# Transformer trunk layer with modulated norms, three mixing branches and gated FFN

A Trainium2 kernel in Tile, and a series of changes to it. Each change is traced through the code, then its result is given.

The kernel computes one layer on 256 tokens: modulated norms, three mixing branches, an output projection with residual, and an FFN. Weights arrive by DMA in raw rooms (four `raw` slots plus the tags in `rooms["extra"]`), ScalarE and VectorE split them into `hi` and `lo` halves, and `mm3` adds three TensorE products into PSUM banks. From the second FFN block on, `paired` computes two column blocks together from sums of the left operand and from weight differences kept in the `places` tags. Tags of the pool `slot` have one slot each, `scr` has three, and `raw`, `whi`, `wlo`, `acc` and `misc` have four. Tile orders everything by tracked accesses and slot releases, with a few explicit `issue_after` edges.

## The inputs

The reference program's inputs, by name, type and shape:

~~~text
x: float32 [1, 256, 2048]
c: float32 [1, 2048]
w_ada: float32 [1, 2048, 12288]
b_ada: float32 [1, 12288]
norm1_gain: float32 [1, 2048]
norm2_gain: float32 [1, 2048]
w_in: float32 [1, 2048, 13840]
sb_q_gain: float32 [1, 128]
sb_k_gain: float32 [1, 128]
dil_q_gain: float32 [1, 128]
dil_k_gain: float32 [1, 128]
w_gla_a: float32 [1, 16, 512]
b_gla_a: float32 [1, 512]
gla_out_gain: float32 [1, 256]
w_br_sb: float32 [1, 768, 2048]
w_br_dil: float32 [1, 256, 2048]
w_br_gla: float32 [1, 1024, 2048]
w_out: float32 [1, 2048, 2048]
w_ffn_in: float32 [1, 2048, 11264]
w_ffn_out: float32 [1, 5632, 2048]
~~~

## The kernel

This version passes the check below. Parts that the changes do not touch are left out, as marked.

~~~python
from contextlib import ExitStack, contextmanager, nullcontext
import numpy as np
import concourse.bass as bass
import concourse.tile as tile
from concourse import mybir
from concourse.masks import make_identity
from concourse._compat import with_exitstack
F32 = mybir.dt.float32
F32R = mybir.dt.float32r
U8 = mybir.dt.uint8
AF = mybir.ActivationFunctionType
ALU = mybir.AluOpType
AX = mybir.AxisListType
P = 128
T = 256
NT = T // P
D = 2048
KC = D // P
DFF = 5632
NB = 512
EPS = 1e-6
COL_A = 7680
COL_G = 7696
N_SB = 6
N_DIL = 6
N_GLA = 4
SEG_SHIFT1, SEG_SCALE1, SEG_GATE1, SEG_SHIFT2, SEG_SCALE2, SEG_GATE2 = range(6)
RATE_IN, RATE_MID, RATE_FFN = 0.8, 0.6, 0.4
DEFER = 4
AHEAD = 4000
WARM = (22, 43, 10, 3)
FIN = 13
GROUPS = ((0, 3), (3, 7), (7, 11), (11, 16))
PIECES = ((0, 3), (3, 4), (7, 4), (11, 2), (13, 3))
GLA_LEVELS = (1, 2, 4, 8, 16, 32, 64)
NFF = 11
RANK = 16
ROW_N1, ROW_N2, ROW_SBQ, ROW_SBK, ROW_DILQ, ROW_DILK, ROW_GB, ROW_GG = 16, 32, 48, 49, 50, 51, 52, 56
def shape_constants():
# ... lines 40 to 46 left out
    for window, dil in ((128, 1), (512, 4), (2048, 16)):
        ok = (delta >= 0) & (delta % dil == 0) & (delta <= window)
        dist.append(np.where(ok, delta, 1e30).astype(np.float32))
    dist = np.stack(dist, axis=1)
    masks = []
    for lv in GLA_LEVELS:
        seg = (i[:, None] // (2 * lv)) == (i[None, :] // (2 * lv))
        masks.append(seg & ((i[:, None] // lv) % 2 == 0) & ((i[None, :] // lv) % 2 == 1))
    masks.append(i[:, None] == i[None, :])
    masks = np.stack(masks, axis=1).astype(np.float32)
    return {"k_low": low, "k_causal": causal, "k_dist": dist, "k_lvl": masks}
@with_exitstack
def trunk(ctx: ExitStack, tc: tile.TileContext, I, out):
    nc = tc.nc
    const = ctx.enter_context(tc.tile_pool(name="const", bufs=1))
    slot = ctx.enter_context(tc.tile_pool(name="slot", bufs=1))
    wp = ctx.enter_context(tc.tile_pool(name="wp", bufs=4))
    sp = ctx.enter_context(tc.tile_pool(name="sp", bufs=3))
    psa = ctx.enter_context(tc.tile_pool(name="psa", bufs=4, space=bass.MemoryType.PSUM))
    psm = ctx.enter_context(tc.tile_pool(name="psm", bufs=4, space=bass.MemoryType.PSUM))
    far = ctx.enter_context(tc.tile_pool(name="far", bufs=1, space=bass.MemoryType.DRAM))
    uid = [0]
    def nm(base):
        uid[0] += 1
        return f"{base}_{uid[0]}"
    def S(tag, shape, dtype=F32):
        return slot.tile(shape, dtype, tag=tag, name=nm(tag))
    def small(shape, dtype=F32, bufs=8):
        return sp.tile(shape, dtype, tag="tiny", name=nm("tiny"), bufs=bufs)
    def scr(shape, dtype=F32):
        return sp.tile(shape, dtype, tag="scr", name=nm("scr"))
    def acc_bank(shape=None):
        return psa.tile(shape or [P, NB], F32, tag="acc", name=nm("acc"))
    def misc_bank(shape):
        return psm.tile(shape, F32, tag="misc", name=nm("misc"))
    @contextmanager
    def prio(offset=AHEAD):
        with tc.high_priority(offset=offset):
            start = tc.cur_priority
            yield
            n = tc.cur_priority - start
        tc.cur_priority += n
    state = {"rate": 0.0}
    bg = []
    after = []
    later = []
    def tick(n):
        state["due"] = state.get("due", 0.0) + n
        while state["due"] >= 1.0:
            state["due"] -= 1.0
            for work in (bg, after):
                if work and next(work[0], "end") == "end":
                    work.pop(0)
    def flush():
        while bg or after:
            tick(1)
    def load_weights(src, k0, k1, b, w=NB, spare=(), ahead=True):
        parts = []
        step = (2 * NB) // w
        with prio() if ahead else nullcontext():
            for ka in range(k0, k1, step):
                n = min(step, k1 - ka)
                raw = raw_tile(src, ka, b, n)
                i = len(spare) - (k1 - ka)
                if i >= 0:
                    hi = S(spare[i], [P, step, w], F32R)
                    lo = S(spare[i + 1], [P, step, w], F32R)
                else:
                    hi, lo = halves_room()
                with tc.issue_after(state["casts_after"]) if "casts_after" in state else nullcontext():
                    halve(hi[:, :n, :], lo[:, :n, :], raw[:, :n, :])
                parts += [(hi[:, i, :], lo[:, i, :]) for i in range(n)]
        return parts
    rooms = {"extra": (), "n": 0}
    def raw_tile(src, ka, b, n=2):
        i = rooms["n"] % (4 + len(rooms["extra"]))
        rooms["n"] += 1
        if i < 4:
            raw = wp.tile([P, 2, NB], F32, tag="raw", name=nm("raw"))
        else:
            raw = S(rooms["extra"][i - 4], [P, 2, NB])
        nc.sync.dma_start(raw[:, :n, :], src[b][:, ka : ka + n, :])
        return raw
    def halves_room():
        return [wp.tile([P, 2, NB], F32R, tag=tag, name=nm(tag), bufs=4) for tag in ("whi", "wlo")]
    def halve(hi, lo, raw):
        nc.scalar.copy(hi, raw)
        state["split"] = in_order(lo, raw, hi.bitcast(F32), op=ALU.subtract)
    def in_order(*args, **kw):
        with tc.issue_after(state["split"].ins) if "ordered" in state else nullcontext():
            return nc.vector.tensor_tensor(*args, **kw)
    def mm3(ps, lh, ll, rh, rl, start, stop, seeded=False):
        nc.tensor.matmul(ps, lh, rh, start=start, stop=False, skip_group_check=seeded)
        nc.tensor.matmul(ps, lh, rl, start=False, stop=False, skip_group_check=seeded)
        state["mm"] = nc.tensor.matmul(ps, ll, rh, start=False, stop=stop, skip_group_check=seeded)
    def block(pss, act, src, k0, k1, b, base=0, w=None, tiles=range(NT), go_on=False, more=False, seeded=False, steps={}):
        if w is None:
            w = load_weights(src, k0, k1, b)
        for k in range(k0, k1):
            if (k - k0) % 2 == 0 and tiles[-1] == NT - 1:
                tick(state["rate"])
            if k - k0 == DEFER and later:
                with tc.issue_after(state["mm"].ins), prio():
                    later.pop()()
            if k in steps:
                with tc.issue_after(state["mm"].ins), prio(2 * AHEAD):
                    steps[k]()
            wh, wl = w[k - k0]
            for t in tiles:
                h, l = act(base + k, t)
                mm3(pss[t], h, l, wh, wl, k == k0 and not go_on, k == k1 - 1 and not more, seeded)
    def split_from_psum(hi, lo, ps):
        nc.scalar.copy(hi, ps)
        nc.vector.tensor_tensor(lo, ps, hi.bitcast(F32), op=ALU.subtract)
    ident = const.tile([P, P], F32, name="ident")
    make_identity(nc, ident)
    made = next(i for i in reversed(nc.cur_bb.bb.instructions) if i.engine == mybir.EngineType.Pool)
    eps_c = const.tile([P, 3], F32, name="eps_c")
    nc.vector.memset(eps_c[:, 2:3], 1.0)
    ones_r = const.tile([P, P], F32R, name="ones_r")
    nc.vector.tensor_copy(ones_r, eps_c[:, 2:3].to_broadcast([P, P]))
    ones = ones_r.bitcast(F32)
    nc.vector.memset(eps_c[:, 0:1], EPS)
    nc.vector.memset(eps_c[:, 1:2], 1.5)
    nc.scalar.preload_act_table_set("natural_log_exp_and_others")
    first = prio(40000)
    first.__enter__()
    def by_chunk(name):
        return I[name].rearrange("o (k p) -> (o k) p", p=P)
    crow = S("H7", [P, P])
    nc.sync.dma_start(crow[0:KC, :], by_chunk("c"))
    c_ps = misc_bank([P, KC])
    c_turn = nc.tensor.transpose(c_ps, crow[:KC, :], ident[:KC, :KC])
    csil = const.tile([P, KC], F32, name="csil")
    ctmp = small([P, KC])
    nc.scalar.activation(ctmp, c_ps, AF.Exp, scale=-1.0)
    nc.vector.tensor_scalar(ctmp, ctmp, 1.0, None, op0=ALU.add)
    nc.vector.reciprocal(ctmp, ctmp)
    nc.vector.tensor_mul(csil, ctmp, c_ps)
    first.__exit__(None, None, None)
    rows = S("H6", [P, P])
    brow = S("H5", [P, P])
    vec = const.tile([P, 58], F32, name="vec")
    bada = const.tile([P, 96], F32, name="bada")
    def load_vectors():
        nc.sync.dma_start(rows[16:32, :], by_chunk("norm1_gain"))
        nc.sync.dma_start(brow[0:96, :], by_chunk("b_ada"))
        nc.sync.dma_start(rows[32:48, :], by_chunk("norm2_gain"))
        with tc.issue_after(made):
            for r, name in (
                (ROW_SBQ, "sb_q_gain"),
# ... lines 198 to 200 left out
            ):
                nc.gpsimd.dma_start(rows[r : r + 1, :], I[name])
            nc.gpsimd.dma_start(rows[ROW_GB : ROW_GB + 4, :], by_chunk("b_gla_a"))
            nc.gpsimd.dma_start(rows[ROW_GG : ROW_GG + 2, :], by_chunk("gla_out_gain"))
            nc.gpsimd.dma_start(rows[0:16, :], by_chunk("c"))
    def turn_vectors():
        cols_ps = misc_bank([P, 64])
        nc.tensor.transpose(cols_ps[:, :58], rows[:58, :], ident[:58, :58])
        nc.scalar.copy(vec, cols_ps[:, :58])
        bada_ps = misc_bank([P, 96])
        state["row_turn"] = nc.tensor.transpose(bada_ps, brow[:96, :], ident[:96, :96])
        nc.scalar.copy(bada, bada_ps)
    def rsqrt_parts(ss, inv_n, shape):
        v = small(shape)
        nc.vector.tensor_scalar(v, ss, inv_n, EPS, op0=ALU.mult, op1=ALU.add)
        y = small(shape)
        nc.scalar.activation(y, v, AF.Ln)
        nc.scalar.activation(y, y, AF.Exp, scale=-0.5)
        z = small(shape)
        nc.vector.scalar_tensor_tensor(z, y, y, v, op0=ALU.mult, op1=ALU.mult)
        nc.vector.tensor_scalar(z, z, -0.5, 1.5, op0=ALU.mult, op1=ALU.add)
        return y, z
    def rsqrt(ss, inv_n, shape):
        v = small(shape)
        nc.vector.tensor_scalar(v, ss, inv_n, EPS, op0=ALU.mult, op1=ALU.add)
        y = small(shape)
        nc.scalar.activation(y, v, AF.Ln)
        nc.scalar.activation(y, y, AF.Exp, scale=-0.5)
        z = small(shape)
        nc.vector.tensor_mul(z, y, y)
        nc.vector.tensor_mul(z, z, v)
        nc.vector.tensor_scalar(z, z, -0.5, 1.5, op0=ALU.mult, op1=ALU.add)
        nc.vector.tensor_mul(y, y, z)
        return y
    w_ada = I["ada_rest"]
    def ada_mac(acc, raw, k):
        c = csil[:, k : k + 1]
        if k == 0:
            nc.vector.tensor_scalar(acc, raw, c, None, op0=ALU.mult)
        else:
            nc.vector.scalar_tensor_tensor(acc, raw, c, acc, op0=ALU.mult, op1=ALU.add)
    ADA_TAGS = ("T4", "T5", "OS0", "OS1", "OS2", "OD")
    mod1 = const.tile([P, 2, KC], F32, name="mod1")
    def ada_group(k0, k1, tags=ADA_TAGS, between=None):
        n = k1 - k0
        sh, sc = mod1[:, 0, k0:k1], mod1[:, 1, k0:k1]
        count = 0
        pieces = -(-n // 4)
        for i in range(pieces):
            a = k0 + n * i // pieces
            m = k0 + n * (i + 1) // pieces - a
            w = m * P
            acc = S("ada", [P, 2, w])
            for k in range(KC):
                with prio():
                    raw = S(tags[count % len(tags)], [P, 2, w])
                    nc.sync.dma_start(raw, I[f"ada_{a}_{m}"][k])
                    with tc.issue_after(state["macs_after"]) if "macs_after" in state else nullcontext():
                        ada_mac(acc, raw, k)
                count += 1
# ... lines 261 to 273 left out
    def column_sum(ps, acc):
        return nc.tensor.matmul(ps, acc, ones[:, 0:1], start=True, stop=True)
    def turned_sums(dst, acc, behind=None):
        n = dst.shape[1]
        ps = misc_bank([P, n, P])
        for i in range(n):
            with tc.issue_after(behind) if behind is not None else nullcontext():
                nc.tensor.transpose(ps[:, i, :], acc[:, i * P : (i + 1) * P], ident)
        nc.vector.reduce_sum(dst, ps, axis=AX.X)
    def finish_columns(ps, dst, seg, k0, gain_row=None):
        n = dst.shape[1]
        o = seg * KC + k0
        nc.vector.tensor_tensor(dst, ps, bada[:, o : o + n], op=ALU.add)
        if gain_row is not None:
            g = vec[:, gain_row + k0 : gain_row + k0 + n]
            state["finish"] = nc.vector.scalar_tensor_tensor(dst, dst, 1.0, g, op0=ALU.add, op1=ALU.mult)
    ring = {"tags": ("AR0", "AR1"), "n": 0}
    def araw(shape, dtype=F32):
        ring["n"] += 1
        return S(ring["tags"][ring["n"] % len(ring["tags"])], shape, dtype)
    macs = []
    def mac():
        acc, j, k, raw, done = macs.pop(0)
        with tc.issue_after(state["split"].ins):
            ada_mac(acc[j], raw, k)
        if done is not None:
            after.append(done)
    def ada_segment_steps(acc, seg, done):
        for k in range(KC):
            for j in range(2):
                while len(macs) >= len(ring["tags"]):
                    mac()
                raw = araw([P, 2 * NB])
                c0 = (seg - 2) * D + j * 2 * NB
                with prio():
                    nc.sync.dma_start(raw, w_ada[k * P : (k + 1) * P, c0 : c0 + 2 * NB])
                macs.append((acc, j, k, raw, done if (k, j) == (KC - 1, 1) else None))
                yield
    def last_macs():
        while macs:
            mac()
            yield
    xT = [S(f"T{j}", [P, 4, T]) for j in range(4)]
    xin = [S(f"A{9 + j}", [P, 2, NB]) for j in range(4)]
    def load_x():
        for t in range(NT):
            for hf in range(2):
                nc.sync.dma_start(
                    xin[2 * t + hf].rearrange("p a b -> p (a b)"),
                    I["x"][t * P : (t + 1) * P, hf * 2 * NB : (hf + 1) * 2 * NB],
                )
# ... lines 325 to 353 left out
    def keep_warm(n):
        ps = acc_bank()
        for _ in range(n):
            state["warm"] = nc.tensor.matmul(ps, ones_r, wide, start=True, stop=True)
    wide = S("H2", [P, NB], F32R)
    nc.vector.tensor_copy(wide, ones[:, 0:1].to_broadcast([P, NB]))
    hT = ([S(f"H{j}", [P, 4, T], F32R) for j in range(4)], [S(f"H{4 + j}", [P, 4, T], F32R) for j in range(4)])
    def make_h(k, sh, sc, early=False):
        src = xT[k // 4][:, k % 4, :]
        hf = scr([P, T])
        hi = hT[0][k // 4][:, k % 4, :]
        done = nc.scalar.activation(hi, src, AF.Identity, bias=sh, scale=sc)
        state.setdefault("h_first", done)
        state["h_hi"] = done
        if early:
            nc.vector.tensor_scalar(hf, src, sc, sh, op0=ALU.mult, op1=ALU.add)
        else:
            nc.scalar.activation(hf, src, AF.Identity, bias=sh, scale=sc)
        state["h_lo"] = nc.vector.tensor_tensor(hT[1][k // 4][:, k % 4, :], hf, hi.bitcast(F32), op=ALU.subtract)
    def h_at(k, t):
        c = slice(t * P, (t + 1) * P)
        return hT[0][k // 4][:, k % 4, c], hT[1][k // 4][:, k % 4, c]
    w_in = I["w_in"]
    A = [None] * 13
# ... lines 378 to 380 left out
    LAST = len(GROUPS) - 1
    def proj_block(g, b, w=None, carry=False):
        k0, k1 = GROUPS[g]
        go_on = bool(carried)
# ... lines 385 to 405 left out
    def h_group(g):
        k0, k1 = GROUPS[g]
        sh, sc = gains[g]
        for k in range(k0, k1):
            make_h(k, sh[:, k - k0 : k - k0 + 1], sc[:, k - k0 : k - k0 + 1], g == 0)
# ... lines 411 to 416 left out
        def load(ks):
            for k in ks:
                raw = S(tags[k % len(tags)], [P, 2, w])
                nc.sync.dma_start(raw, I[f"ada_{k0}_{n}"][k])
                raws.append(raw)
# ... lines 422 to 441 left out
        def last_mac(q):
            return ada_mac(acc[:, :, chunk(q)], raws[KC - 1][:, :, chunk(q)], KC - 1)
# ... lines 444 to 477 left out
    qg_sb = const.tile([P, 2], F32, name="qgains")
# ... lines 479 to 510 left out
    def head(c, t):
        return A[c // 4][:, t, (c % 4) * P : (c % 4 + 1) * P]
    def head2(c):
        return A[c // 4][:, :, (c % 4) * P : (c % 4 + 1) * P]
    def heads(b):
        return A[b].rearrange("p t (h d) -> p t h d", d=P)
# ... lines 517 to 536 left out
    def qk_turn(parts, behind=None):
        for b, h0, h1, gain in parts:
            for h in range(h0, h1, 2):
                ps = misc_bank([P, NT, 2, P])
                for t in range(NT):
                    for i in range(2):
                        with tc.issue_after(behind) if behind is not None else nullcontext():
                            nc.tensor.transpose(ps[:, t, i, :], heads(b)[:, t, h + i, :], ident)
                nc.scalar.activation(heads(b)[:, :, h : h + 2, :], ps, AF.Copy, scale=gain(h))
# ... lines 546 to 556 left out
        def on_diagonal(x):
            d = x.rearrange("p (b c) -> p b c", c=P)[:, 0:3:2, :]
            nc.vector.tensor_mul(d, d, both)
# ... lines 560 to 644 left out
        def at(x, h, t):
            return x[:, h * T + t * P : h * T + (t + 1) * P]
        def scatter_diagonal():
            for t in range(NT):
                ps = misc_bank([P, N_GLA, P])
                for h in range(N_GLA):
                    nc.tensor.matmul(ps[:, h, :], at(kT, h, t), at(qT, h, t), start=True, stop=True)
                nc.vector.copy_predicated(
                    sc_same[:, t * N_GLA : (t + 1) * N_GLA, :],
                    lvl[:, len(GLA_LEVELS), :].unsqueeze(1).to_broadcast([P, N_GLA, P]), ps
                )
# ... lines 656 to 694 left out
        def vh(h, t):
            return A[11 + h // 2][:, t, (h % 2) * T : (h % 2 + 1) * T]
# ... lines 697 to 717 left out
    def dilated():
        qk_turn(dil_parts, state["mm"].ins)
        prob = [S(f"T{j}", [P, 2, W3]) for j in range(3)]
        mx = const.tile([P, NT, N_DIL], F32, name="dmax")
        sm = const.tile([P, NT, N_DIL], F32, name="dsum")
# ... lines 723 to 741 left out
        G = lambda x, g: x[:, :, 2 * g : 2 * g + 2]
# ... lines 743 to 752 left out
    def mixture_rows(prob, sm, lse, den, spans):
        G = lambda x, g: x[:, :, 2 * g : 2 * g + 2]
        coef = const.tile([P, NT, N_DIL], F32, name="dcoef")
        for g in range(3):
            nc.vector.tensor_mul(G(coef, g), G(sm, g), den)
        nc.vector.reciprocal(coef, coef)
        nc.vector.tensor_mul(coef, coef, lse)
        for h in range(N_DIL):
            p = prob[h // 2][:, h % 2, :]
            for t, (a, b) in enumerate(spans):
                nc.vector.tensor_scalar(p[:, a:b], p[:, a:b], coef[:, t, h : h + 1], None, op0=ALU.mult)
# ... lines 764 to 782 left out
    def columns(seg, acc):
        for _ in range(4):
            yield
        v = const.tile([P, KC], F32, name=nm("mod2"))
        for i in range(0, KC, 4):
            turned_sums(v[:, i : i + 4], acc[:, i * P : (i + 4) * P], state["mm"].ins)
            yield
        finish_columns(v, v, seg, 0, ROW_N2 if seg == SEG_SCALE2 else None)
        mod2[seg] = v
# ... lines 792 to 815 left out
    def halves(acc):
        return [acc[:, : 2 * NB], acc[:, 2 * NB :]]
    def background():
        for seg in (SEG_SHIFT2, SEG_GATE1, SEG_SCALE2):
            if seg == SEG_GATE1:
                acc = [S(f"T{4 + j}", [P, 2 * NB]) for j in range(2)]
                yield from ada_segment_steps(acc, seg, rows_of("gate1", seg, acc))
            else:
                acc = S("ada", [P, D])
                yield from ada_segment_steps(halves(acc), seg, columns(seg, acc))
        yield from last_macs()
# ... lines 827 to 854 left out
    def gate_block(n, br):
        pss = [acc_bank() for _ in range(NT)]
        block(pss, h_at, w_in, 0, KC, 15 + 4 * br + n)
        g = S(gtags[n % 2][br], [P, NT, NB])
        with prio():
            for t in range(NT):
                if n == 0:
                    nc.scalar.copy(g[:, t, :], pss[t])
                else:
                    nc.scalar.activation(g[:, t, :], pss[t], AF.Sigmoid)
        gates[n, br] = g
# ... lines 866 to 882 left out
    for j in range(2):
        hi = S(gtag[0][j], [P, 4, T], F32R)
        lo = S(gtag[1][j], [P, 4, T], F32R)
        for t in range(NT):
            o = og[t].rearrange("p h d -> p (h d)")
            ps = misc_bank([P, 4, P])
            for i in range(4):
                c = 4 * j + i
                nc.tensor.transpose(ps[:, i, :], o[:, c * P : (c + 1) * P], ident)
            for par in range(2):
                gcol = vec[:, ROW_GG + par : ROW_GG + par + 1]
                src = ps[:, par:4:2, :]
                dh = hi[:, par:4:2, t * P : (t + 1) * P]
                dl = lo[:, par:4:2, t * P : (t + 1) * P]
                nc.scalar.activation(dh, src, AF.Copy, scale=gcol)
                nc.vector.scalar_tensor_tensor(dl, src, gcol, dh.bitcast(F32), op0=ALU.mult, op1=ALU.subtract)
        ogT[0].append(hi)
        ogT[1].append(lo)
    def sb_at(k, t):
        c = slice(t * P, (t + 1) * P)
        return sb_hi[k // 2][:, k % 2, c], sb_lo[k // 2][:, k % 2, c]
    def dil_at(k, t):
        c = slice(t * P, (t + 1) * P)
        return od[:, 0, k, c], od[:, 1, k, c]
    def gla_at(k, t):
        c = slice(t * P, (t + 1) * P)
        return ogT[0][k // 4][:, k % 4, c], ogT[1][k // 4][:, k % 4, c]
    ytags = (("A9", "A10"), ("A0", "A1"), ("T1", "T2"), ("A5", "A6"))
    yT = []
    def transpose_split(src, hi, lo, t):
        ps = misc_bank([P, 4, P])
        for i in range(4):
            nc.tensor.transpose(ps[:, i, :], src[:, i * P : (i + 1) * P], ident)
        c = slice(t * P, (t + 1) * P)
        split_from_psum(hi[:, :, c], lo[:, :, c], ps)
    def y_block(n):
        y = S("T3", [P, NT, NB])
        for br, (src, kc, act) in enumerate(
            ((I["w_br_sb"], 6, sb_at), (I["w_br_dil"], 2, dil_at), (I["w_br_gla"], 8, gla_at))
        ):
            pss = [misc_bank([P, NB]) if br == 1 else acc_bank() for _ in range(NT)]
            block(pss, act, src, 0, kc, n)
            with prio():
                for t in range(NT):
                    g = gates[n, br][:, t, :]
# ... lines 928 to 933 left out
        lo = S(ytags[n][1], [P, 4, T], F32R)
        def turn():
            for t in range(NT):
                transpose_split(y[:, t, :], hi, lo, t)
        later.append(turn)
        yT.append((hi, lo))
    for br in range(3):
        gate_block(1, br)
# ... lines 942 to 949 left out
    tc.keep_in_program_order(nc.scalar.preload_act_table_set("natural_log_exp_and_others"))
    def y_at(k, t):
        c = slice(t * P, (t + 1) * P)
        return yT[k // 4][0][:, k % 4, c], yT[k // 4][1][:, k % 4, c]
    while "gate1" not in state:
        tick(1)
    gate1 = state["gate1"]
    x2 = []
    x2ss = const.tile([P, NT, 4], F32, name="x2ss")
    def residual(n, t, ps):
        xr = x2[n][:, t, :]
        tmp = scr([P, NB])
        nc.vector.tensor_mul(tmp, gate1[n], ps)
        nc.vector.tensor_add(xr, xr, tmp)
        junk = scr([P, NB])
        nc.scalar.activation(junk, xr, AF.Square, accum_out=x2ss[:, t, n : n + 1])
        nc.sync.dma_start(x2_far[:, n, t], xr)
    x2_far = far.tile([P, 4, NT, NB], F32, name="x2_far")
    def turn_x2(n, t):
        ps = misc_bank([P, 4, P])
        for i in range(4):
            nc.tensor.transpose(ps[:, i, :], x2[n][:, t, i * P : (i + 1) * P], ident)
        return ps
    def keep_turned(n):
        for t in range(NT):
            nc.scalar.copy(turned[n][:, :, t * P : (t + 1) * P], turn_x2(n, t))
    def norm2_steps(t):
        ss = small([P, 1])
        nc.vector.reduce_sum(ss, x2ss[:, t, :], axis=AX.X)
        r, r2 = rsqrt_parts(ss, 1.0 / D, [P, 1])
        diag = scr([P, P])
        nc.vector.tensor_scalar(diag, ident, r, r2, op0=ALU.mult, op1=ALU.mult)
        c = slice(t * P, (t + 1) * P)
        got = {}
        def turn():
            got["last"] = turn_x2(3, t)
        def norm():
            ps = misc_bank([P, P])
            nc.tensor.matmul(ps, ones, diag, start=True, stop=True)
            rows = scr([P, P])
            nc.scalar.copy(rows, ps)
            for j in range(KC // 4):
                xs, hf = scr([P, 4, P]), scr([P, 4, P])
                src = turned[j][:, :, c] if j < 3 else got["last"]
                nc.vector.tensor_tensor(xs, src, rows.unsqueeze(1).to_broadcast([P, 4, P]), op=ALU.mult)
                for i in range(4):
                    k = 4 * j + i
                    if i % 2:
                        nc.vector.tensor_scalar(
                            hf[:, i, :], xs[:, i, :], sc2[:, k : k + 1], sh2[:, k : k + 1], op0=ALU.mult, op1=ALU.add
                        )
                    else:
                        nc.scalar.activation(
                            hf[:, i, :], xs[:, i, :], AF.Identity, bias=sh2[:, k : k + 1], scale=sc2[:, k : k + 1]
                        )
                hi = h2[0][j][:, :, c]
                nc.scalar.copy(hi, hf)
                nc.vector.tensor_tensor(h2[1][j][:, :, c], hf, hi.bitcast(F32), op=ALU.subtract)
        return {4: turn, 9: norm}
    h2 = ([S(f"H{j}", [P, 4, T], F32R) for j in range(4)], [S(f"H{4 + j}", [P, 4, T], F32R) for j in range(4)])
    turned = [S(f"A{13 + n}", [P, 4, T]) for n in range(3)]
    for n in range(4):
        xr = S(("A2", "A3", "A4", "A8")[n], [P, NT, NB])
        nc.sync.dma_start(xr, I["x"][:, n * NB : (n + 1) * NB].rearrange("(t p) c -> p t c", p=P))
        x2.append(xr)
    for n in range(3):
        pss = [acc_bank() for _ in range(NT)]
        block(pss, y_at, I["w_out"], 0, KC, n)
        with prio():
            for t in range(NT):
                residual(n, t, pss[t])
        later.append(lambda n=n: keep_turned(n))
    w = load_weights(I["w_out"], 0, KC, 3, spare=("T0", "T3", "OS0", "OS1", "OS2", "OD", "A7", "A11"))
    flush()
    sh2, sc2 = mod2[SEG_SHIFT2], mod2[SEG_SCALE2]
    steps = {8: later.pop()}
    for t in range(NT):
        ps = acc_bank()
        block({t: ps}, y_at, None, 0, KC, 0, w=w, tiles=(t,), steps=steps)
        with prio(2 * AHEAD):
            residual(3, t, ps)
            steps = norm2_steps(t)
    def h2_at(k, t):
        c = slice(t * P, (t + 1) * P)
        return h2[0][k // 4][:, k % 4, c], h2[1][k // 4][:, k % 4, c]
    ftags = ["A0", "A1", "A5", "A6", "A7", "A9", "A10", "A11", "A12", "T0", "T1", "T2", "T3", "T4", "T5",
             "OS0", "OS1", "OS2", "OD", "KD", "H0", "H1"]
    w_ff = I["w_ffn_in"]
    def gate2_bg():
        acc = halves(S("ada", [P, D]))
        yield from ada_segment_steps(acc, SEG_GATE2, rows_of("gate2", SEG_GATE2, acc))
        yield from last_macs()
    state["rate"] = RATE_FFN
    ring["tags"] = ("AR0", "AR1", "KC")
    act = []
    act_sums = []
    LATE = {8: ("KC", "AR0"), 9: ("AR1", "A15")}
    def left_sums(tags, scratch, xh, xl):
        hi, lo = (S(tag, [P, 4, 2, P], F32R) for tag in tags)
        full, raw = S(scratch[0], [P, 4, T]), S(scratch[1], [P, 4, 2, P])
        nc.vector.tensor_tensor(full, xh.bitcast(F32), xl.bitcast(F32), op=ALU.add)
        (a0, a1), (b0, b1) = ([full[:, c : c + 2, t * P : (t + 1) * P] for t in range(NT)] for c in (0, 2))
        nc.vector.tensor_tensor(raw[:, 0], a1, b1, op=ALU.add)
        nc.vector.tensor_tensor(raw[:, 1], raw[:, 0], a0, op=ALU.subtract)
        nc.vector.tensor_tensor(raw[:, 2], a0, a1, op=ALU.subtract)
        nc.vector.tensor_tensor(raw[:, 3], b0, raw[:, 1], op=ALU.subtract)
        nc.scalar.copy(hi, raw)
        nc.vector.tensor_tensor(lo, raw, hi.bitcast(F32), op=ALU.subtract)
        return hi, lo
    def paired(act, sums, places, src, b0, b1, p0, p1, k1):
        (c11, c21), (c12, c22) = p0, p1
        n = len(sums)
        side, held = misc_bank([P, NB]), scr([P, NB])
        def halved(raw):
            hi, lo = halves_room()
            halve(hi, lo, raw)
            return hi, lo
        def differ(x, y, tag=None, into=None):
            d = S(tag, [P, 2, NB]) if into is None else into
            state["split"] = in_order(d, x, y, op=ALU.subtract)
            return d
        with prio():
            raws = {(c, b, g): raw_tile(src, 4 * g + c, b) for c, b in ((0, b0), (0, b1), (2, b1), (2, b0)) for g in range(n)}
            raws = [[raws[c, b, g] for c in (0, 2) for b in (b0, b1)] for g in range(n)]
            t1 = [differ(r[1], r[0], p[0]) for p, r in zip(places, raws)]
            t2 = [differ(r[3], t, p[1]) for p, r, t in zip(places, raws, t1)]
            first = [halved(r[0]) for r in raws] + [halved(t) for t in t1]
            t3 = [differ(r[3], r[1], p[0]) for p, r in zip(places, raws)]
            first += [halved(t) for t in t2] + [halved(r[2]) for r in raws] + [halved(t) for t in t3]
        rest = []
        for q in range(2 * n):
            g, k = q % n, 4 * n + 2 * q
            if q < n:
                with prio():
                    differ(raws[g][2], t2[g], into=t2[g])
            w = load_weights(src, k, k + 2, b0)
            with prio():
                rest.append((w, halved(raws[g][3] if q < n else t2[g])))
        def add(dst):
            with prio(2 * AHEAD):
                nc.vector.tensor_tensor(dst, c21, held, op=ALU.add)
        def times(ps, left, right, g, start=False):
            hi, lo = right
            for i in range(2):
                h, l = left(g, i)
                mm3(ps, h, l, hi[:, i, :], lo[:, i, :], start and i == 0, i == 1, seeded=True)
        def product(ps, left, start=False):
            for g in range(n):
                times(ps, left, first.pop(0), g, start and g == 0)
        total = lambda q: lambda g, i: (sums[g][0][:, q, i, :], sums[g][1][:, q, i, :])
        part = lambda c, t: lambda g, i: act(4 * g + c + i, t)
        product(c11, part(0, 0), True)
        with prio(2 * AHEAD):
            nc.scalar.copy(c21, c11)
        product(side, total(0), True)
        with prio(2 * AHEAD):
            nc.scalar.copy(held, side)
        product(c21, total(1))
        add(c12)
        product(c11, part(2, 0))
        product(c21, total(2))
        add(c22)
        for q, (w, right) in enumerate(rest):
            k = 4 * n + 2 * q
            block(p0, act, None, k, k + 2, 0, w=w, go_on=True, more=True, seeded=True)
            if q < n:
                times(c12, total(3), right, q)
            else:
                times(c21, part(2, 1), right, q - n)
        block(p0, act, src, 8 * n, k1, b0, go_on=True, seeded=True)
    for i in range(NFF):
        pg = [acc_bank() for _ in range(NT)]
        if i == 0:
            w = load_weights(w_ff, 0, KC, 0, spare=("A12", "KD", "A9", "A10", "A0", "A1", "T1", "T2"))
            for t in range(NT):
                block(pg, h2_at, None, 0, KC, 0, w=w, tiles=(t,), steps=steps if t == 0 else {})
            bg.append(gate2_bg())
            pu = [acc_bank() for _ in range(NT)]
        else:
            pu = [acc_bank() for _ in range(NT)]
            state["rate"] = (2 if i < 7 else 4) * RATE_FFN
            paired(h2_at, h2_sums, [("A13", "A14")], w_ff, i, NFF + i, pg, pu, KC)
            state["rate"] = 0.0
            if i in LATE:
                assert not macs
                with prio():
                    act_sums.append(left_sums(LATE[i], ("A13", "A14"), *act[i - min(LATE)]))
        sgs = []
        with prio():
            for t in range(NT):
                sg = scr([P, NB])
                nc.scalar.activation(sg, pg[t], AF.Silu)
                sgs.append(sg)
        if i == 0:
            block(pu, h2_at, w_ff, 0, KC, NFF)
            h2_sums = [left_sums(("A2", "A3"), ("A13", "A14"), h2[0][0], h2[1][0])]
            rooms["extra"] = ("A4", "A8")
            state["ordered"] = True
        else:
            block(pu, h2_at, w_ff, 4, KC, NFF + i, go_on=True, seeded=True)
        hi = S(ftags[2 * i], [P, 4, T], F32R)
        lo = S(ftags[2 * i + 1], [P, 4, T], F32R)
        with prio():
            for t in range(NT):
                nc.vector.tensor_mul(sgs[t], sgs[t], pu[t])
        def turn(sgs=sgs, hi=hi, lo=lo):
            for t in range(NT):
                transpose_split(sgs[t], hi, lo, t)
        later.append(turn)
        act.append((hi, lo))
    x2 = []
    for n in range(4):
        xr = S(f"H{4 + n}", [P, NT, NB])
        nc.sync.dma_start(xr, x2_far[:, n])
        x2.append(xr)
    def act_at(k, t):
        c = slice(t * P, (t + 1) * P)
        return act[k // 4][0][:, k % 4, c], act[k // 4][1][:, k % 4, c]
    LASTK, LASTC = 4, NB // 2
    def add_out(n, t, ps, a=0, end=NB, base=0, store=True):
        tmp = scr([P, end - a])
        nc.vector.tensor_mul(tmp, gate2[n][:, a:end], ps[:, a - base : end - base])
        xr = x2[n][:, t, a:end]
        nc.vector.tensor_add(xr, xr, tmp)
        if store:
            nc.sync.dma_start(out[t * P : (t + 1) * P, n * NB + a : n * NB + end], xr)
    KF = 4 * NFF
    CUT = KF - 14
    w_fo = I["w_ffn_out"]
    K0 = 4 * len(act_sums)
    for n in range(4):
        if n % 2 == 0:
            rooms["extra"] = ("A4", "A8", "H2", "H3")[: 2 + n]
            both = [[acc_bank() for _ in range(NT)] for _ in range(2)]
            paired(act_at, act_sums, [("A13", "A14"), ("A2", "A3")], w_fo, n, n + 1, *both, KF)
        pss = both[n % 2]
        if n == 3:
            rooms["extra"] = ()
            block(pss, act_at, w_fo, K0, CUT, n, more=True, go_on=True, seeded=True)
            w = load_weights(w_fo, CUT, KF, n, spare=("H2", "H3", "H4", "H5", "A2", "A3"))
            block(pss, act_at, None, CUT, KF, 0, w=w, tiles=(0,), go_on=True, seeded=True)
            with prio():
                add_out(n, 0, pss[0])
            block(pss, act_at, None, CUT, KF - LASTK, 0, w=w, tiles=(1,), go_on=True, more=True, seeded=True)
            side = acc_bank()
            for cols, ps in ((slice(0, NB - LASTC), pss[1][:, : NB - LASTC]), (slice(NB - LASTC, NB), side[:, :LASTC])):
                for k in range(KF - LASTK, KF):
                    wh, wl = w[k - CUT]
                    h, l = act_at(k, 1)
                    mm3(ps, h, l, wh[:, cols], wl[:, cols], k == KF - LASTK and cols.start > 0, k == KF - 1, seeded=True)
                if cols.start == 0:
                    add_out(n, 1, pss[1], end=NB - LASTC)
                    add_out(n, 1, pss[1], NB - LASTC, store=False)
            add_out(n, 1, side, NB - LASTC, base=NB - LASTC)
        else:
            if n == 1:
                block(pss, act_at, w_fo, K0, KF, n, go_on=True, seeded=True)
            if n == 0:
                flush()
                gate2 = state["gate2"]
                with prio():
                    for t in range(NT):
                        add_out(n, t, pss[t])
                continue
            kept = S("H4", [P, NT, NB])
            with prio():
                for t in range(NT):
                    nc.scalar.copy(kept[:, t, :], pss[t])
            for t in range(NT):
                add_out(n, t, kept[:, t, :])
_INS = ["x", "c", "b_ada", "norm1_gain", "norm2_gain", "sb_q_gain", "sb_k_gain", "dil_q_gain", "dil_k_gain", "w_gla_a",
        "b_gla_a", "gla_out_gain"]
def in_blocks(w, starts):
    k = w.shape[0] // P
    return np.stack([w[:, c : c + NB].reshape(k, P, NB).transpose(1, 0, 2) for c in starts])
def laid_out(w):
    blocks = lambda a: range(0, a.shape[1], NB)
    gates = [COL_G + NB * i for i in range(12)]
    out = {"w_in": in_blocks(w["w_in"], [NB * i for i in range(15)] + gates)}
    out["in_a"] = w["w_in"][:, COL_A : COL_A + RANK].reshape(KC, P, RANK).transpose(1, 0, 2)
    for name in ("w_br_sb", "w_br_dil", "w_br_gla", "w_out", "w_ffn_in", "w_ffn_out"):
        out[name] = in_blocks(w[name], blocks(w[name]))
    ada = w["w_ada"][:, : 2 * D].reshape(KC, P, 2, KC, P)
    for a, m in PIECES:
        out[f"ada_{a}_{m}"] = ada[:, :, :, a : a + m].reshape(KC, P, 2, m * P)
    out["ada_rest"] = w["w_ada"][:, 2 * D :]
    return {name: np.ascontiguousarray(a) for name, a in out.items()}
def kernel(**inputs):
    import concourse.bacc as _bacc
    from concourse.bass_utils import run_bass_kernel_spmd as _run
    nc = _bacc.Bacc("TRN2", target_bir_lowering=False, num_devices=1, dynamic_dma_scratch_size=4096)
    arrays, aps = {}, {}
    for name in _INS:
# ... lines 1243 to 1248 left out
    for name, a in arrays.items():
        aps[name] = nc.dram_tensor(name, a.shape, mybir.dt.from_np(a.dtype), kind="ExternalInput").ap()
    out = nc.dram_tensor("out", (T, D), F32, kind="ExternalOutput").ap()
# ... lines 1252 to 1256 left out
~~~

## The check

Each version is built for the chip and then run in the instruction-level simulator with its race detector on. The run must end, and the outputs must be finite and agree with the reference within bounds. A version can fail by a data race (a PSUM bank conflict among them), a semaphore race, a deadlock, NaN or inf, wrong values, a read of memory that it has not written, or a refusal by the build. The simulator fills memory that was never written with NaN and refuses most reads of bytes that still belong to an earlier tile. Tile gives a tile its slot at its first write; tiles of one tag take their slots in the order in which the code first writes them, while other ready work may be reordered; a deadlock over slots is found when the kernel is built.

## Change 1, to the kernel above

~~~diff
--- before.py
+++ after.py
@@ -139,7 +139,7 @@
         nc.tensor.matmul(ps, lh, rh, start=start, stop=False, skip_group_check=seeded)
         nc.tensor.matmul(ps, lh, rl, start=False, stop=False, skip_group_check=seeded)
         state["mm"] = nc.tensor.matmul(ps, ll, rh, start=False, stop=stop, skip_group_check=seeded)
-    def block(pss, act, src, k0, k1, b, base=0, w=None, tiles=range(NT), go_on=False, more=False, seeded=False, steps={}):
+    def block(pss, act, src, k0, k1, b, base=0, w=None, tiles=range(NT), go_on=False, more=False, seeded=False):
         if w is None:
             w = load_weights(src, k0, k1, b)
         for k in range(k0, k1):
@@ -148,9 +148,6 @@
             if k - k0 == DEFER and later:
                 with tc.issue_after(state["mm"].ins), prio():
                     later.pop()()
-            if k in steps:
-                with tc.issue_after(state["mm"].ins), prio(2 * AHEAD):
-                    steps[k]()
             wh, wl = w[k - k0]
             for t in tiles:
                 h, l = act(base + k, t)
@@ -965,49 +962,31 @@
         nc.scalar.activation(junk, xr, AF.Square, accum_out=x2ss[:, t, n : n + 1])
         nc.sync.dma_start(x2_far[:, n, t], xr)
     x2_far = far.tile([P, 4, NT, NB], F32, name="x2_far")
-    def turn_x2(n, t):
-        ps = misc_bank([P, 4, P])
-        for i in range(4):
-            nc.tensor.transpose(ps[:, i, :], x2[n][:, t, i * P : (i + 1) * P], ident)
-        return ps
-    def keep_turned(n):
-        for t in range(NT):
-            nc.scalar.copy(turned[n][:, :, t * P : (t + 1) * P], turn_x2(n, t))
-    def norm2_steps(t):
+    def norm2(t):
         ss = small([P, 1])
         nc.vector.reduce_sum(ss, x2ss[:, t, :], axis=AX.X)
         r, r2 = rsqrt_parts(ss, 1.0 / D, [P, 1])
-        diag = scr([P, P])
-        nc.vector.tensor_scalar(diag, ident, r, r2, op0=ALU.mult, op1=ALU.mult)
         c = slice(t * P, (t + 1) * P)
-        got = {}
-        def turn():
-            got["last"] = turn_x2(3, t)
-        def norm():
-            ps = misc_bank([P, P])
-            nc.tensor.matmul(ps, ones, diag, start=True, stop=True)
-            rows = scr([P, P])
-            nc.scalar.copy(rows, ps)
-            for j in range(KC // 4):
-                xs, hf = scr([P, 4, P]), scr([P, 4, P])
-                src = turned[j][:, :, c] if j < 3 else got["last"]
-                nc.vector.tensor_tensor(xs, src, rows.unsqueeze(1).to_broadcast([P, 4, P]), op=ALU.mult)
-                for i in range(4):
-                    k = 4 * j + i
-                    if i % 2:
-                        nc.vector.tensor_scalar(
-                            hf[:, i, :], xs[:, i, :], sc2[:, k : k + 1], sh2[:, k : k + 1], op0=ALU.mult, op1=ALU.add
-                        )
-                    else:
-                        nc.scalar.activation(
-                            hf[:, i, :], xs[:, i, :], AF.Identity, bias=sh2[:, k : k + 1], scale=sc2[:, k : k + 1]
-                        )
-                hi = h2[0][j][:, :, c]
-                nc.scalar.copy(hi, hf)
-                nc.vector.tensor_tensor(h2[1][j][:, :, c], hf, hi.bitcast(F32), op=ALU.subtract)
-        return {4: turn, 9: norm}
-    h2 = ([S(f"H{j}", [P, 4, T], F32R) for j in range(4)], [S(f"H{4 + j}", [P, 4, T], F32R) for j in range(4)])
-    turned = [S(f"A{13 + n}", [P, 4, T]) for n in range(3)]
+        for j in range(KC // 4):
+            xs = scr([P, NB])
+            nc.vector.tensor_scalar(xs, x2[j][:, t, :], r, r2, op0=ALU.mult, op1=ALU.mult)
+            ps = misc_bank([P, 4, P])
+            for i in range(4):
+                nc.tensor.transpose(ps[:, i, :], xs[:, i * P : (i + 1) * P], ident)
+            hf = scr([P, 4, P])
+            for i in range(4):
+                k = 4 * j + i
+                if i % 2:
+                    nc.vector.tensor_scalar(
+                        hf[:, i, :], ps[:, i, :], sc2[:, k : k + 1], sh2[:, k : k + 1], op0=ALU.mult, op1=ALU.add
+                    )
+                else:
+                    nc.scalar.activation(
+                        hf[:, i, :], ps[:, i, :], AF.Identity, bias=sh2[:, k : k + 1], scale=sc2[:, k : k + 1]
+                    )
+            hi = h2[0][j][:, :, c]
+            nc.scalar.copy(hi, hf)
+            nc.vector.tensor_tensor(h2[1][j][:, :, c], hf, hi.bitcast(F32), op=ALU.subtract)
     for n in range(4):
         xr = S(("A2", "A3", "A4", "A8")[n], [P, NT, NB])
         nc.sync.dma_start(xr, I["x"][:, n * NB : (n + 1) * NB].rearrange("(t p) c -> p t c", p=P))
@@ -1018,17 +997,16 @@
         with prio():
             for t in range(NT):
                 residual(n, t, pss[t])
-        later.append(lambda n=n: keep_turned(n))
     w = load_weights(I["w_out"], 0, KC, 3, spare=("T0", "T3", "OS0", "OS1", "OS2", "OD", "A7", "A11"))
     flush()
     sh2, sc2 = mod2[SEG_SHIFT2], mod2[SEG_SCALE2]
-    steps = {8: later.pop()}
+    h2 = ([S(f"H{j}", [P, 4, T], F32R) for j in range(4)], [S(f"H{4 + j}", [P, 4, T], F32R) for j in range(4)])
     for t in range(NT):
         ps = acc_bank()
-        block({t: ps}, y_at, None, 0, KC, 0, w=w, tiles=(t,), steps=steps)
-        with prio(2 * AHEAD):
+        block({t: ps}, y_at, None, 0, KC, 0, w=w, tiles=(t,))
+        with prio():
             residual(3, t, ps)
-            steps = norm2_steps(t)
+            norm2(t)
     def h2_at(k, t):
         c = slice(t * P, (t + 1) * P)
         return h2[0][k // 4][:, k % 4, c], h2[1][k // 4][:, k % 4, c]
@@ -1122,7 +1100,7 @@
         if i == 0:
             w = load_weights(w_ff, 0, KC, 0, spare=("A12", "KD", "A9", "A10", "A0", "A1", "T1", "T2"))
             for t in range(NT):
-                block(pg, h2_at, None, 0, KC, 0, w=w, tiles=(t,), steps=steps if t == 0 else {})
+                block(pg, h2_at, None, 0, KC, 0, w=w, tiles=(t,))
             bg.append(gate2_bg())
             pu = [acc_bank() for _ in range(NT)]
         else:
@@ -1144,7 +1122,6 @@
             block(pu, h2_at, w_ff, 0, KC, NFF)
             h2_sums = [left_sums(("A2", "A3"), ("A13", "A14"), h2[0][0], h2[1][0])]
             rooms["extra"] = ("A4", "A8")
-            state["ordered"] = True
         else:
             block(pu, h2_at, w_ff, 4, KC, NFF + i, go_on=True, seeded=True)
         hi = S(ftags[2 * i], [P, 4, T], F32R)
~~~

The change replaces `norm2_steps`, with its deferred `turn` and `norm` and the early `keep_turned` transposes, by one `norm2(t)` that scales, transposes and splits `x2` after the last residual, and it drops `state["ordered"]`. Two things are to be checked: whether the three `scr` slots can rotate through `residual` and `norm2` without a circular wait, and whether `halve` and `differ` need no imposed order to share `A13`, `A14` and `wlo`.

`residual` writes `tmp`, reads it in `tensor_add`, then writes `junk`, which nothing reads. For each `j`, `norm2` writes `xs`, reads it in four transposes into one misc bank, fills `hf` from that bank, and reads `hf` in `nc.scalar.copy(hi, hf)` and in the subtraction. `scr` has three slots, and each of these tiles has its last access ahead of the next one's first write. `H0` to `H7` held `hT`, which `gate_block` read earlier. Each of these waits points back in the code.

In `paired`, `t1` in `A13` is read by the `differ` of `t2` and by `halved(t)`, both written before `t3`, the next holder. In `A14`, `halved` reads `t2` before the in-place `differ` overwrites it, a tracked write after read.

`first` lists its pairs in the order in which `product` pops them. With four `wlo` slots, pair j gets its slot once the matmuls of pair j - 4 have run, and they read no later pair. Tracked accesses order each sharing.

Verdict: it passes the check.

Result: the version passed the check.

## Change 2, on top of change 1

~~~diff
--- before.py
+++ after.py
@@ -1047,13 +1047,20 @@
             state["split"] = in_order(d, x, y, op=ALU.subtract)
             return d
         with prio():
-            raws = {(c, b, g): raw_tile(src, 4 * g + c, b) for c, b in ((0, b0), (0, b1), (2, b1), (2, b0)) for g in range(n)}
+            raws = {(c, b, g): raw_tile(src, 4 * g + c, b) for c, b in ((0, b0), (0, b1), (2, b0), (2, b1)) for g in range(n)}
             raws = [[raws[c, b, g] for c in (0, 2) for b in (b0, b1)] for g in range(n)]
             t1 = [differ(r[1], r[0], p[0]) for p, r in zip(places, raws)]
-            t2 = [differ(r[3], t, p[1]) for p, r, t in zip(places, raws, t1)]
-            first = [halved(r[0]) for r in raws] + [halved(t) for t in t1]
-            t3 = [differ(r[3], r[1], p[0]) for p, r in zip(places, raws)]
-            first += [halved(t) for t in t2] + [halved(r[2]) for r in raws] + [halved(t) for t in t3]
+            first = [halved(r[0]) for r in raws]
+            t2 = []
+            for p, r, t in zip(places, raws, t1):
+                first.append(halved(t))
+                t2.append(differ(r[3], t, p[1]))
+            first += [halved(t) for t in t2]
+            t3 = []
+            for p, r in zip(places, raws):
+                first.append(halved(r[2]))
+                t3.append(differ(r[3], r[1], p[0]))
+            first += [halved(t) for t in t3]
         rest = []
         for q in range(2 * n):
             g, k = q % n, 4 * n + 2 * q
@@ -1122,6 +1129,7 @@
             block(pu, h2_at, w_ff, 0, KC, NFF)
             h2_sums = [left_sums(("A2", "A3"), ("A13", "A14"), h2[0][0], h2[1][0])]
             rooms["extra"] = ("A4", "A8")
+            state["ordered"] = True
         else:
             block(pu, h2_at, w_ff, 4, KC, NFF + i, go_on=True, seeded=True)
         hi = S(ftags[2 * i], [P, 4, T], F32R)
~~~

The change loads the `(2, b0)` raws before the `(2, b1)` raws in `paired`, interleaves `differ` with `halved`, and sets `state["ordered"]` after the first FFN block. Two things are to be checked: whether `first` still lists the halves in the order in which `product` pops them, and whether the `in_order` chain never puts a subtraction ahead of one that must release its raw room, `places` tile or `wlo` slot.

`product` runs five times and pops `len(sums)` pairs each time: for `r[0]`, `t1`, `t2`, `r[2]` and `t3`. The new loops append all `halved(r[0])`, then `halved(t)` over `t1`, then over `t2`, then `halved(r[2])`, then over `t3`. `differ` calls between them append nothing to `first`, so ten pairs for two groups keep their order.

For two groups the chain starts with two `t1`, two `lo` of `r[0]`, the `lo` of `t1[0]`, then `t2[0]`. In output pass 0 eight loads share six rooms. The seventh, `(2, b1)`, takes the room of `r[0]`, released by the first and third subtractions, and its first reader `t2[0]` is the sixth. `t3` takes `p[0]` after `t2` and the `lo` of `t1`, both ahead of it. Pair j waits for the matmuls of pair j - 4, which read no later pair. In `rest`, loads 9 to 12 return to `r[1]` and `r[2]`, last read by `t3` and by the `differ` at q < n, all ahead. The chain runs with every release.

Verdict: it passes the check.

Result: the version passed the check.

## Change 3, on top of change 2

~~~diff
--- before.py
+++ after.py
@@ -1064,12 +1064,9 @@
         rest = []
         for q in range(2 * n):
             g, k = q % n, 4 * n + 2 * q
-            if q < n:
-                with prio():
-                    differ(raws[g][2], t2[g], into=t2[g])
             w = load_weights(src, k, k + 2, b0)
             with prio():
-                rest.append((w, halved(raws[g][3] if q < n else t2[g])))
+                rest.append((w, halved(raws[g][3] if q < n else differ(raws[g][2], t2[g], into=t2[g]))))
         def add(dst):
             with prio(2 * AHEAD):
                 nc.vector.tensor_tensor(dst, c21, held, op=ALU.add)
@@ -1129,7 +1126,6 @@
             block(pu, h2_at, w_ff, 0, KC, NFF)
             h2_sums = [left_sums(("A2", "A3"), ("A13", "A14"), h2[0][0], h2[1][0])]
             rooms["extra"] = ("A4", "A8")
-            state["ordered"] = True
         else:
             block(pu, h2_at, w_ff, 4, KC, NFF + i, go_on=True, seeded=True)
         hi = S(ftags[2 * i], [P, 4, T], F32R)
~~~

The change moves the in-place `differ` on `t2[g]` from before `load_weights` in the first half of the `rest` loop to its point of use in the second half, and removes `state["ordered"]`. Two things are to be checked: whether `raws[g][2]` can give up its room to a `load_weights` raw that the code issues before that `differ`, and whether `t2[g]` is overwritten only after its earlier `halved` has read it.

In output pass 0, two groups load eight raws over six rooms; `raws[0][2]` and `raws[1][2]` are the fifth and sixth. The `rest` loads are the ninth to twelfth, so those at q = 2 and q = 3 return to these two rooms. The `differ` that last reads each room now stands after that load, so a load into `A4` or `A8`, one slot each, must wait for it. The `differ` needs only its raw and the earlier `halved(t)` of `t2[g]`. It writes in place, so it takes no new slot, and with the key `ordered` gone `in_order` adds no edge from the load's own `halve`. It is ready work, runs ahead, and releases the room. In the FFN four raws and two `rest` loads fit six rooms; pass 2 has eight rooms.

`halved(t)` reads `t2[g]` in the copy and in the subtraction. The in-place `differ` is a tracked write after those reads, and the `halved` in `rest` reads it afterwards. `right` gets the same value for `times(c21, part(2, 1), right, q - n)`.

Verdict: it passes the check.

Result: the version passed the check.

## Change 4, on top of change 2

~~~diff
--- before.py
+++ after.py
@@ -1171,7 +1171,7 @@
         if n == 3:
             rooms["extra"] = ()
             block(pss, act_at, w_fo, K0, CUT, n, more=True, go_on=True, seeded=True)
-            w = load_weights(w_fo, CUT, KF, n, spare=("H2", "H3", "H4", "H5", "A2", "A3"))
+            w = load_weights(w_fo, CUT, KF, n, spare=[f"H{j}" for j in range(2, 8)])
             block(pss, act_at, None, CUT, KF, 0, w=w, tiles=(0,), go_on=True, seeded=True)
             with prio():
                 add_out(n, 0, pss[0])
~~~

The change gives the last `load_weights` of `w_ffn_out` the spare tags `H2` to `H7`, where the last pair was `A2` and `A3` and is now `H6` and `H7`. Two things are to be checked: whether `x2[2]` in `H6` has its last reader before the new `hi` half is needed, and whether `x2[3]` in `H7` has its last reader before the new `lo` half is needed.

`KF` is 44 and `CUT` is 30, so `load_weights` walks `ka` from 30 to 42 in steps of two, with `i = len(spare) - (k1 - ka)`. At `ka` = 42, `i` is 4: `hi` goes to `H6` and `lo` to `H7`. `H6` holds `x2[2]`, whose last readers are the `tensor_add` and the store of `add_out` in pass 2. That `add_out` reads `kept`, filled from finished banks, and is written before this load. `H6` is released in time.

`H7` has one slot, and it holds `x2[3]`. Its readers are the `add_out` calls of pass 3, all written after this load. The first, `add_out(n, 0, pss[0])`, waits for the block over `CUT` to `KF`, whose matmuls at k = 42 and 43 read the `lo` half meant for `H7`. That half is written by the subtraction in `in_order`, which waits for the slot. So `lo` waits for `x2[3]`, `x2[3]` for `add_out`, `add_out` for `pss[0]`, and `pss[0]` for `lo`. No slot can be given, and the build deadlocks.

Verdict: it deadlocks.

Result: the version deadlocked.

~~~text
DeadlockException: Deadlock detected!
Tile H7_2784_13201 (needed by I-13203, InstTensorTensor from kernel.py::137) is waiting for a slot of tag 'H7' of pool 'slot' (bufs=1); all of that tag's slots are held by H7_2462_11586.
If the tiles on a line above must be live at the same time, raise bufs= for their tag or give some of them another tag.
  line 1237, in kernel: with tile.TileContext(nc) as tc:
~~~
